# Two-layer token-mixing trunk with product-key expert lookup over 256 tokens

A Trainium2 kernel in Tile, and a series of changes to it. Each change is traced through the code, then its result is given.

Each of two layers runs `mix` (recurrence, attention and retention, each projected from the same normalized tokens) and then `peer`, which picks 16 experts per head by product keys and sums their outputs into `xs`. The large projections and the expert matmuls run on `hi`/`lo` float32r pairs; PSUM tiles have the tags `acc`, `tr` and `hd`. In `peer` the tile `Gt` has 104 slots of 256 tokens; `hid(a)` writes slot `a % CG`, `wbuild` multiplies 64 rows by their gate weights, and `p_split` and `ymm` consume them. Until `hid` reaches them, the upper slots also hold the regions handed out by `early`: `keyT`, `qs`, `scs` and the `topk` buffers. `Side` interleaves generators with the main loop: `adv` grants time, only the front generator is stepped, and semaphores for the resulting data dependences follow from the order in which the code issues accesses.

## The inputs

The reference program's inputs, by name, type and shape:

~~~text
x: float32 [1, 256, 1024]
ln1_w: float32 [2, 1024]
w_in: float32 [2, 1024, 2304]
ret_log_decay: float32 [2, 2, 4]
ret_gn_w: float32 [2, 256]
lru_conv_w: float32 [2, 4, 256]
lru_conv_b: float32 [2, 256]
lru_gate_w: float32 [2, 2, 2, 4, 64, 64]
lru_gate_b: float32 [2, 2, 2, 256]
lru_lambda: float32 [2, 2, 256]
attn_q_norm: float32 [2, 64]
attn_k_norm: float32 [2, 64]
w_out: float32 [2, 1024, 1024]
ln2_w: float32 [2, 1024]
peer_wq: float32 [2, 1024, 2048]
peer_keys: float32 [2, 8, 2, 128, 128]
peer_u: float32 [2, 16384, 1024]
peer_v: float32 [2, 16384, 1024]
lnf_w: float32 [1024]
~~~

## The kernel

This version passes the check below.

~~~python
from contextlib import ExitStack
import numpy as np
import concourse.bass as bass
import concourse.tile as tile
from concourse import mybir
from concourse._compat import with_exitstack
F32 = mybir.dt.float32
F32R = mybir.dt.float32r
BF16 = mybir.dt.bfloat16
U32 = mybir.dt.uint32
AF = mybir.ActivationFunctionType
ALU = mybir.AluOpType
AX = mybir.AxisListType
PSUM = bass.MemoryType.PSUM
P = 128
D = 1024
T = 256
NT = 2
DEPTH = 2
EPS = 1e-6
ND = D // P
RH = 4
HD = 64
NK = 128
PH = 8
TOPK = 16
MUL, ADD, SUB, POW, EQ = ALU.mult, ALU.add, ALU.subtract, ALU.pow, ALU.is_equal
BIG = 3.0e38
GC = 0.7978845608028654
GA = 0.044715
SW = 64
CG = 104
NR = 11
TB = 8
VP = (0, 1)
UP = (0, 1)
B_H0, B_H1, B_Y0 = 2.2, 2.4, 2.0
LAG = 8.0
def constants():
    f = np.float32
    ident = np.eye(P, dtype=f)
    t = np.arange(T, dtype=f)
    lin = np.linspace(0.0, 1.0, HD // 2, dtype=f)
    ret_inv = (f(1.0) / np.power(f(10000.0), lin, dtype=f)).astype(f)
    ang = (t[:, None] * ret_inv[None, :]).astype(f)
    ang = np.concatenate([ang, ang], -1)
    rc, rs = np.cos(ang).astype(f), np.sin(ang).astype(f)
    rs[:, :32] *= -1
    n = HD // 4
    ax_inv = np.power(f(10000.0), (-np.arange(n, dtype=f) / f(n)).astype(f), dtype=f)
    rows = (np.arange(T) // 64).astype(f)
    cols = (np.arange(T) % 64).astype(f)
    ar = (rows[:, None] * ax_inv[None]).astype(f)
    ac = (cols[:, None] * ax_inv[None]).astype(f)
    aa = np.concatenate([ar, ar, ac, ac], -1)
    acs, asn = np.cos(aa).astype(f), np.sin(aa).astype(f)
    asn[:, 0:16] *= -1
    asn[:, 32:48] *= -1
    rope = np.stack([rc, rs, acs, asn], 1).reshape(NT, P, 4, HD).transpose(1, 0, 2, 3)
    j = np.arange(T)[:, None]
    i = np.arange(T)[None, :]
    mn = np.stack([np.maximum(i - j, 0), np.maximum(j - i, 0)], 0).astype(f)
    mn = mn.reshape(2, NT, P, T).transpose(2, 0, 1, 3)
    iota = np.broadcast_to(np.arange(P, dtype=f), (P, P))
    return {
        "c_ident": np.ascontiguousarray(ident),
        "c_rope": np.ascontiguousarray(rope),
        "c_mn": np.ascontiguousarray(mn),
        "c_iota": np.ascontiguousarray(iota),
    }
class Side:
    def __init__(self):
        self.q = []
        self.debt = 0.0
    def add(self, gen):
        self.q.append(gen)
    def adv(self, us):
        self.debt += us
        while self.q and self.debt > 0:
            try:
                self.debt -= next(self.q[0])
            except StopIteration:
                self.q.pop(0)
        if not self.q:
            self.debt = 0.0
    def flush(self):
        self.adv(1e9)
@with_exitstack
def trunk(ctx, tc, x, ln1_w, w_in, ret_log_decay, ret_gn_w, lru_conv_w, lru_conv_b, lru_gate_w,
          lru_gate_b, lru_lambda, attn_q_norm, attn_k_norm, w_out, ln2_w, peer_wq, peer_kt,
          peer_ut, peer_v, lnf_w, c_ident, c_rope, c_mn, c_iota, out, layers=DEPTH, do_peer=True):
    nc = tc.nc
    V, A, G, TE = nc.vector, nc.scalar, nc.gpsimd, nc.tensor
    cp = ctx.enter_context(tc.tile_pool(name="cp", bufs=1))
    sp = ctx.enter_context(tc.tile_pool(name="sp", bufs=2))
    ps = ctx.enter_context(tc.tile_pool(name="ps", bufs=2, space=PSUM))
    side = Side()
    def acc_tile():
        return ps.tile([P, 512], F32, tag="acc", bufs=4, name="acc")
    def tr_tile():
        return ps.tile([P, 512], F32, tag="tr", bufs=2, name="tr")
    def hd_tile():
        return ps.tile([P, 512], F32, tag="hd", bufs=2, name="hd")
    def raw_tile():
        return sp.tile([P, D], F32, tag="raw", bufs=5, name="raw")
    def hl_tiles():
        return (sp.tile([P, D], F32R, tag="hi", bufs=3, name="hi"),
                sp.tile([P, D], F32R, tag="lo", bufs=3, name="lo"))
    def split(src, hi, lo, lo_eng=None):
        A.activation(hi, src, AF.Copy)
        (lo_eng or V).tensor_sub(lo, src, hi.bitcast(F32))
    xs = cp.tile([P, NT, D], F32, name="xs")
    nc.sync.dma_start(xs, x.rearrange("b (n p) d -> p (b n) d", p=P))
    ident = cp.tile([P, P], F32, name="ident")
    nc.scalar.dma_start(ident, c_ident)
    rope = cp.tile([P, NT, 4, HD], F32, name="rope")
    nc.scalar.dma_start(rope, c_rope)
    iota = cp.tile([P, P], F32, name="iota")
    nc.scalar.dma_start(iota, c_iota)
    mhalf = cp.tile([P, 32], F32, name="mhalf")
    V.memset(mhalf, -0.5)
    lg = cp.tile([P, DEPTH * 2 * RH], F32, name="lg")
    nc.scalar.dma_start(lg, ret_log_decay.rearrange("l d h -> (l d h)").unsqueeze(0)
                        .to_broadcast([P, DEPTH * 2 * RH]))
    def norm_rows(wrow, tt, dst):
        sq = raw_tile()
        st = sp.tile([P, 2], F32, tag="nst", bufs=4, name="nst")
        A.activation(sq, xs[:, tt], AF.Square, accum_out=st[:, 0:1])
        V.tensor_scalar(st[:, 1:2], st[:, 0:1], 1.0 / D, EPS, op0=MUL, op1=ADD)
        rs = sp.tile([P, 1], F32, tag="nrs", bufs=4, name="nrs")
        G.tensor_tensor(rs, st[:, 1:2], mhalf[:, :1], op=POW)
        V.scalar_tensor_tensor(dst, xs[:, tt], rs, wrow, op0=MUL, op1=MUL)
    def norm_T(w, hiT, loT):
        wb = raw_tile()
        nc.scalar.dma_start(wb, w.unsqueeze(0).to_broadcast([P, D]))
        for tt in range(NT):
            xn = raw_tile()
            norm_rows(wb, tt, xn)
            for hf in range(2):
                pt = tr_tile()
                for k in range(4):
                    c = hf * 4 + k
                    TE.transpose(pt[:, k * P:(k + 1) * P], xn[:, c * P:(c + 1) * P], ident)
                pv = pt.rearrange("p (k t) -> p k t", k=4)
                o = (slice(None), slice(hf * 4, hf * 4 + 4), slice(tt * P, (tt + 1) * P))
                split(pv, hiT[o], loT[o])
    def three(o, lh, ll, rh, rl, first, last, skip=False):
        TE.matmul(o, lh, rh, start=first, stop=False, skip_group_check=skip)
        TE.matmul(o, lh, rl, start=False, stop=False, skip_group_check=skip)
        TE.matmul(o, ll, rh, start=False, stop=last, skip_group_check=skip)
    hT = cp.tile([P, ND, T], F32R, name="hT")
    lT = cp.tile([P, ND, T], F32R, name="lT")
    iotT = cp.tile([P, P, TB], BF16, name="iotT")
    pcol = cp.tile([P, 2, DEPTH * 11], F32, name="pcol")
    hgb = cp.tile([P, 2, DEPTH, 4], F32, name="hgb")
    c2 = cp.tile([P, 2, DEPTH, 2], F32, name="c2")
    def setup():
        V.tensor_copy(iotT, iota.unsqueeze(2).to_broadcast([P, P, TB]))
        prow = cp.tile([P, 2 * P], F32, name="prow")
        V.memset(prow, 0.0)
        for l in range(DEPTH):
            nc.scalar.dma_start(prow[l * NR:l * NR + 4], lru_conv_w[l])
            nc.scalar.dma_start(prow[l * NR + 4:l * NR + 5], lru_conv_b[l:l + 1])
            nc.scalar.dma_start(prow[l * NR + 5:l * NR + 9], lru_gate_b[l].rearrange("a b c -> (a b) c"))
            nc.scalar.dma_start(prow[l * NR + 9:l * NR + 11], lru_lambda[l])
        for ct in range(2):
            pt = tr_tile()
            TE.transpose(pt[:, :P], prow[:, ct * P:(ct + 1) * P], ident)
            V.tensor_copy(pcol[:, ct], pt[:, :DEPTH * NR])
        NL = 2 * DEPTH * 2
        lam = cp.tile([P, 2, DEPTH, 2], F32, name="lam")
        for l in range(DEPTH):
            V.tensor_copy(lam[:, :, l], pcol[:, :, l * NR + 9:l * NR + 11])
            V.tensor_scalar(hgb[:, :, l], pcol[:, :, l * NR + 5:l * NR + 9], 0.5, None, op0=MUL)
        lamf = lam.rearrange("p a b c -> p (a b c)")
        lt = [cp.tile([P, NL], F32, name=f"lt{i}") for i in range(5)]
        V.scalar_tensor_tensor(lt[0], lamf, -1.0, lamf, op0=MUL, op1=ALU.max)
        A.activation(lt[1], lt[0], AF.Exp, scale=-1.0)
        V.tensor_scalar(lt[2], lt[1], 2.0, None, op0=ADD)
        V.reciprocal(lt[2], lt[2])
        V.tensor_mul(lt[1], lt[1], lt[2])
        V.tensor_mul(lt[2], lt[1], lt[1])
        V.memset(lt[3], 1.0 / 15.0)
        for c in (13, 11, 9, 7, 5, 3, 1):
            V.tensor_mul(lt[3], lt[3], lt[2])
            V.tensor_scalar(lt[3], lt[3], 1.0 / c, None, op0=ADD)
        V.scalar_tensor_tensor(lt[3], lt[3], 2.0, lt[1], op0=MUL, op1=MUL)
        V.tensor_scalar(lt[4], lamf, -1.0, 0.0, op0=MUL, op1=ALU.max)
        V.tensor_add(lt[3], lt[3], lt[4])
        V.tensor_scalar(c2.rearrange("p a b c -> p (a b c)"), lt[3], 2.0, None, op0=MUL)
    def mix(l, mp, ms):
        mixH = mp.tile([P, ND, T], F32R, name="mixH")
        mixL = mp.tile([P, ND, T], F32R, name="mixL")
        gwt = mp.tile([P, 2, 4, P], F32, name="gwt")
        G.memset(gwt, 0.0)
        gsrc = lru_gate_w[l].rearrange("d g n k m -> n k (d g) m")
        for n in range(4):
            q = (n % 2) * 64
            nc.scalar.dma_start(gwt[q:q + 64, n // 2, :, q:q + 64], gsrc[n])
        qkw = mp.tile([P, 2, HD], F32, name="qkw")
        nc.scalar.dma_start(qkw[:, 0], attn_q_norm[l:l + 1].to_broadcast([P, HD]))
        nc.scalar.dma_start(qkw[:, 1], attn_k_norm[l:l + 1].to_broadcast([P, HD]))
        gnw = mp.tile([P, 256], F32, name="gnw")
        nc.scalar.dma_start(gnw, ret_gn_w[l:l + 1].to_broadcast([P, 256]))
        mnt = mp.tile([P, 2, NT, T], F32, tag="hh", name="mnt")
        nc.scalar.dma_start(mnt, c_mn)
        norm_T(ln1_w[l], hT, lT)
        if l == 0:
            setup()
        acw = mp.tile([P, NT, 2, HD], F32, name="acw")
        asw = mp.tile([P, NT, 2, HD], F32, name="asw")
        qk4 = qkw.rearrange("p q (r s e) -> p q r s e", r=2, s=2)
        for tt in range(NT):
            G.tensor_mul(acw[:, tt], qkw, rope[:, tt, 2].unsqueeze(1).to_broadcast([P, 2, HD]))
            as4 = asw[:, tt].rearrange("p q (r s e) -> p q r s e", r=2, s=2)
            rs4 = rope[:, tt, 3].rearrange("p (r s e) -> p r s e", r=2, s=2)
            for s in range(2):
                G.tensor_mul(as4[:, :, :, s], qk4[:, :, :, 1 - s],
                             rs4[:, :, s].unsqueeze(1).to_broadcast([P, 2, 2, 16]))
        V.tensor_scalar(gnw, gnw, 0.5, None, op0=MUL)
        dec = mp.tile([P, RH, NT, T], F32, name="dec")
        for h in range(RH):
            tmp = ms.tile([P, NT, T], F32, tag="aro", name="dtmp")
            fw = lg[:, (l * 2) * RH + h:(l * 2) * RH + h + 1]
            bw = lg[:, (l * 2 + 1) * RH + h:(l * 2 + 1) * RH + h + 1]
            V.tensor_scalar(tmp, mnt[:, 1], bw, None, op0=MUL)
            V.scalar_tensor_tensor(tmp, mnt[:, 0], fw, tmp, op0=MUL, op1=ADD)
            A.activation(dec[:, h], tmp, AF.Exp)
        xpad = mp.tile([P, 2, T + 4], F32, name="xpad")
        gb = mp.tile([P, 2, T], F32, name="gb")
        V.memset(xpad, 0.0)
        pl = [acc_tile() for _ in range(2)]
        for d2 in range(ND // 2):
            raw = raw_tile()
            nc.sync.dma_start(raw.rearrange("p (k c) -> p k c", k=2),
                              w_in[l, d2 * 2 * P:(d2 + 1) * 2 * P, 1024:1536].rearrange("(k p) c -> p k c", p=P))
            hi, lo = hl_tiles()
            split(raw, hi, lo, G if d2 % 2 else V)
            for k in range(2):
                d = d2 * 2 + k
                for c in range(4):
                    s = slice(k * 512 + c * P, k * 512 + (c + 1) * P)
                    three(pl[c // 2][:, (c % 2) * T:(c % 2 + 1) * T], hi[:, s], lo[:, s], hT[:, d], lT[:, d],
                          d == 0 and c % 2 == 0, d == ND - 1, skip=True)
        A.activation(xpad[:, :, 2:2 + T], pl[0].rearrange("p (c t) -> p c t", c=2), AF.Copy)
        V.tensor_copy(gb, pl[1].rearrange("p (c t) -> p c t", c=2))
        def lru():
            xc = mp.tile([P, 2, T], F32, tag="xc", name="xc")
            for ct in range(2):
                w = lambda j: pcol[:, ct, l * NR + j:l * NR + j + 1]
                V.tensor_scalar(xc[:, ct], xpad[:, ct, 0:T], w(0), w(4), op0=MUL, op1=ADD)
                for j in range(1, 4):
                    V.scalar_tensor_tensor(xc[:, ct], xpad[:, ct, j:j + T], w(j), xc[:, ct], op0=MUL, op1=ADD)
                yield 1.6
            th = mp.tile([P, 2, 2, 2, T], F32, name="th")
            for ct in range(2):
                for dr in range(2):
                    pg = hd_tile()
                    for g in range(2):
                        TE.matmul(pg[:, g * T:(g + 1) * T], gwt[:, ct, dr * 2 + g], xc[:, ct],
                                  start=g == 0, stop=True, skip_group_check=True)
                    for g in range(2):
                        A.activation(th[:, g, dr, ct], pg[:, g * T:(g + 1) * T], AF.Tanh, scale=0.5,
                                     bias=hgb[:, ct, l, dr * 2 + g:dr * 2 + g + 1])
                    yield 0.5
            tm = mp.tile([P, 2, 2, T], F32, tag="tm", name="tm")
            for ct in range(2):
                for dr in range(2):
                    A.activation(tm[:, dr, ct], th[:, 0, dr, ct], AF.Tanh, scale=c2[:, ct, l, dr:dr + 1],
                                 bias=c2[:, ct, l, dr:dr + 1])
            yield 0.5
            rr = mp.tile([P, 2, 2, T], F32, tag="rr", name="rr")
            V.tensor_scalar(rr, tm, 1.0, None, op0=ADD)
            V.reciprocal(rr, rr)
            yield 1.5
            sq = mp.tile([P, 2, 2, T], F32, tag="lsq", name="lsq")
            A.activation(sq, tm, AF.Sqrt)
            aa = tm
            for dr in range(2):
                V.scalar_tensor_tensor(th[:, 1, dr], th[:, 1, dr], 1.0, xc, op0=ADD, op1=MUL)
            yield 1.2
            V.tensor_mul(th[:, 1], th[:, 1], rr)
            V.tensor_scalar(aa, rr, 2.0, -1.0, op0=MUL, op1=ADD)
            yield 1.8
            V.tensor_mul(th[:, 1], th[:, 1], sq)
            yield 1.2
            hh = mp.tile([P, 2, 2, T], F32, tag="hh", name="hh")
            for ct in range(2):
                V.tensor_tensor_scan(hh[:, 0, ct], aa[:, 0, ct], th[:, 1, 0, ct], 0.0, op0=MUL, op1=ADD)
                V.tensor_tensor_scan(hh[:, 1, ct][:, ::-1], aa[:, 1, ct][:, ::-1], th[:, 1, 1, ct][:, ::-1], 0.0,
                                     op0=MUL, op1=ADD)
                yield 0.8
            u = mp.tile([P, 2, T], F32, tag="gu", name="gu")
            A.activation(u, gb, AF.Square)
            V.tensor_scalar(u, u, GC * GA, GC, op0=MUL, op1=ADD)
            G.tensor_mul(u, u, gb)
            A.activation(u, u, AF.Tanh)
            V.scalar_tensor_tensor(u, u, 1.0, gb, op0=ADD, op1=MUL)
            yield 1.0
            V.tensor_add(hh[:, 0], hh[:, 0], hh[:, 1])
            V.scalar_tensor_tensor(u, u, 0.5, hh[:, 0], op0=MUL, op1=MUL)
            split(u, mixH[:, 2:4], mixL[:, 2:4])
            yield 1.8
        side.add(lru())
        pa = [[acc_tile() for _ in range(2)] for _ in range(NT)]
        for d in range(ND):
            raw = raw_tile()
            nc.sync.dma_start(raw[:, :768], w_in[l, d * P:(d + 1) * P, 1536:2304])
            hi, lo = hl_tiles()
            split(raw[:, :768], hi[:, :768], lo[:, :768], G)
            for tt in range(NT):
                t = slice(tt * P, (tt + 1) * P)
                three(pa[tt][0], hT[:, d, t], lT[:, d, t], hi[:, :512], lo[:, :512], d == 0, d == ND - 1)
                three(pa[tt][1][:, :256], hT[:, d, t], lT[:, d, t], hi[:, 512:768], lo[:, 512:768],
                      d == 0, d == ND - 1)
            side.adv(1.5)
        qk = mp.tile([P, NT, 10, HD], F32, name="qk")
        vt = mp.tile([P, NT, P], F32, name="vt")
        for tt in range(NT):
            A.activation(qk[:, tt, 0:8], pa[tt][0].rearrange("p (h e) -> p h e", e=HD), AF.Copy)
            A.activation(qk[:, tt, 8:10], pa[tt][1][:, 0:128].rearrange("p (h e) -> p h e", e=HD), AF.Copy)
            V.tensor_copy(vt[:, tt], pa[tt][1][:, 128:256])
        qT = mp.tile([P, 4, T], F32, name="qT")
        kT = mp.tile([P, 2, T], F32, name="kT")
        srq = mp.tile([P, NT, 10], F32, name="srq")
        pr = mp.tile([P, NT, 8, T], F32, name="pr")
        def att():
            for tt in range(NT):
                sqt = ms.tile([P, 10, HD], F32, tag="art", name="asq")
                A.activation(sqt, qk[:, tt], AF.Square)
                ss = ms.tile([P, 10], F32, tag="ass", name="ass")
                V.tensor_reduce(ss, sqt, axis=AX.X, op=ADD)
                V.tensor_scalar(ss, ss, 1.0 / HD, EPS, op0=MUL, op1=ADD)
                G.tensor_tensor(srq[:, tt], ss, mhalf[:, :10], op=POW)
                ro = ms.tile([P, 10, HD], F32, tag="aro", name="aro")
                rt = ms.tile([P, 10, HD], F32, tag="art", name="art")
                for a, b, w in ((0, 8, 0), (8, 10, 1)):
                    V.tensor_mul(ro[:, a:b], qk[:, tt, a:b],
                                 acw[:, tt, w].unsqueeze(1).to_broadcast([P, b - a, HD]))
                    x5 = qk[:, tt, a:b].rearrange("p h (r s e) -> p h r s e", r=2, s=2)
                    r5 = rt[:, a:b].rearrange("p h (r s e) -> p h r s e", r=2, s=2)
                    s5 = asw[:, tt, w].rearrange("p (r s e) -> p r s e", r=2, s=2)
                    for s in range(2):
                        V.tensor_mul(r5[:, :, :, s], x5[:, :, :, 1 - s],
                                     s5[:, :, s].unsqueeze(1).to_broadcast([P, b - a, 2, 16]))
                yield 2.5
                V.tensor_add(ro, ro, rt)
                k2 = ms.tile([P, 2, 2, HD], F32, tag="k2", name="k2")
                for o in range(2):
                    V.tensor_mul(k2[:, :, o], ro[:, 8:10], srq[:, tt, 8:10].unsqueeze(2).to_broadcast([P, 2, HD]))
                V.tensor_scalar(srq[:, tt], srq[:, tt], HD ** -0.5, None, op0=MUL)
                t = slice(tt * P, (tt + 1) * P)
                pt = tr_tile()
                for c in range(4):
                    TE.transpose(pt[:, c * P:(c + 1) * P], ro[:, 2 * c:2 * c + 2].rearrange("p h e -> p (h e)"), ident)
                V.tensor_copy(qT[:, :, t], pt.rearrange("p (c t) -> p c t", c=4))
                pt = tr_tile()
                for c in range(2):
                    TE.transpose(pt[:, c * P:(c + 1) * P], k2[:, c].rearrange("p o e -> p (o e)"), ident)
                V.tensor_copy(kT[:, :, t], pt[:, :2 * P].rearrange("p (c t) -> p c t", c=2))
                yield 2.5
            sm = mp.tile([P, NT, 8, 4], F32, name="sm")
            for tt in range(NT):
                for c2_ in range(2):
                    pe = [hd_tile(), hd_tile()]
                    for cc in range(2):
                        for o in range(2):
                            q = o * 64
                            TE.matmul(pe[o][:, cc * T:(cc + 1) * T],
                                      qT[q:q + 64, 2 * c2_ + cc, tt * P:(tt + 1) * P], kT[q:q + 64, c2_, :],
                                      start=cc == 0, stop=True, skip_group_check=True)
                    for o in range(2):
                        hs = slice(4 * c2_ + o, 4 * c2_ + o + 3, 2)
                        V.tensor_reduce(sm[:, tt, hs, 0:1], pe[o].rearrange("p (o t) -> p o t", o=2), axis=AX.X,
                                        op=ALU.max)
                        V.scalar_tensor_tensor(sm[:, tt, hs, 1], sm[:, tt, hs, 0], -1.0, srq[:, tt, hs],
                                               op0=MUL, op1=MUL)
                        for cc in range(2):
                            h = 4 * c2_ + 2 * cc + o
                            A.activation(pr[:, tt, h], pe[o][:, cc * T:(cc + 1) * T], AF.Exp,
                                         scale=srq[:, tt, h:h + 1], bias=sm[:, tt, h, 1:2],
                                         accum_out=sm[:, tt, h, 2:3])
                        V.reciprocal(sm[:, tt, hs, 3], sm[:, tt, hs, 2])
                        for cc in range(2):
                            h = 4 * c2_ + 2 * cc + o
                            V.tensor_scalar(pr[:, tt, h], pr[:, tt, h], sm[:, tt, h, 3:4], None, op0=MUL)
                        yield 1.5
            for c in range(4):
                pT = ms.tile([P, 2, NT, T], F32, tag="pT", name="pT")
                for o in range(2):
                    pt = tr_tile()
                    for jt in range(NT):
                        for it in range(NT):
                            TE.transpose(pt[:, (jt * 2 + it) * P:(jt * 2 + it + 1) * P],
                                         pr[:, it, 2 * c + o, jt * P:(jt + 1) * P], ident)
                    (A.copy if o else V.tensor_copy)(pT[:, o], pt.rearrange("p (j t) -> p j t", j=2))
                po = hd_tile()
                g = (c // 2) * HD
                for jt in range(NT):
                    for o in range(2):
                        TE.matmul(po[o * HD:(o + 1) * HD, :T], vt[:, jt, g:g + HD], pT[:, o, jt],
                                  start=jt == 0, stop=jt == 1)
                split(po[:, :T], mixH[:, 4 + c], mixL[:, 4 + c])
                yield 1.2
        side.add(att())
        pr4 = [[acc_tile() for _ in range(2)] for _ in range(NT)]
        for d in range(ND):
            raw = raw_tile()
            nc.sync.dma_start(raw, w_in[l, d * P:(d + 1) * P, 0:1024])
            hi, lo = hl_tiles()
            split(raw, hi, lo, G)
            for tt in range(NT):
                t = slice(tt * P, (tt + 1) * P)
                for hf in range(2):
                    o = slice(hf * 512, (hf + 1) * 512)
                    three(pr4[tt][hf], hT[:, d, t], lT[:, d, t], hi[:, o], lo[:, o], d == 0, d == ND - 1)
            side.adv(1.5)
        rqk = mp.tile([P, NT, 8, HD], F32, tag="rr", name="rqk")
        rv = mp.tile([P, NT, 256], F32, tag="lsq", name="rv")
        rg = mp.tile([P, NT, 256], F32, tag="gu", name="rg")
        for tt in range(NT):
            A.activation(rqk[:, tt], pr4[tt][0].rearrange("p (h e) -> p h e", e=HD), AF.Copy)
            V.tensor_copy(rg[:, tt], pr4[tt][1][:, 256:512])
            A.activation(rv[:, tt], pr4[tt][1][:, 0:256], AF.Copy)
        def ret():
            rT = mp.tile([P, 4, T], F32, tag="tm", name="rT")
            gg = mp.tile([P, NT, 256], F32, tag="xc", name="gg")
            for tt in range(NT):
                ro = ms.tile([P, 8, HD], F32, tag="aro", name="rro")
                rt = ms.tile([P, 8, HD], F32, tag="art", name="rrt")
                V.tensor_mul(ro, rqk[:, tt], rope[:, tt, 0].unsqueeze(1).to_broadcast([P, 8, HD]))
                for s in range(2):
                    a, b = slice(s * 32, s * 32 + 32), slice((1 - s) * 32, (1 - s) * 32 + 32)
                    V.tensor_mul(rt[:, :, a], rqk[:, tt, :, b],
                                 rope[:, tt, 1, a].unsqueeze(1).to_broadcast([P, 8, 32]))
                V.tensor_add(ro, ro, rt)
                pt = tr_tile()
                for c in range(4):
                    TE.transpose(pt[:, c * P:(c + 1) * P], ro[:, 2 * c:2 * c + 2].rearrange("p h e -> p (h e)"), ident)
                A.activation(rT[:, :, tt * P:(tt + 1) * P], pt.rearrange("p (c t) -> p c t", c=4), AF.Copy)
                A.activation(gg[:, tt], rg[:, tt], AF.Tanh, scale=0.5)
                yield 2.5
            for tt in range(NT):
                V.scalar_tensor_tensor(gg[:, tt], gg[:, tt], 1.0, rg[:, tt], op0=ADD, op1=MUL)
                V.tensor_mul(gg[:, tt], gg[:, tt], gnw)
            yield 1.2
            sd = dec
            for h in range(RH):
                q = (h % 2) * 64
                pp = hd_tile()
                for jt in range(NT):
                    TE.matmul(pp[:, jt * T:(jt + 1) * T], rT[q:q + 64, 2 + h // 2, jt * P:(jt + 1) * P],
                              rT[q:q + 64, h // 2, :], start=jt == 0, stop=True, skip_group_check=True)
                V.scalar_tensor_tensor(sd[:, h], pp.rearrange("p (j t) -> p j t", j=2), HD ** -0.5, dec[:, h],
                                       op0=MUL, op1=MUL)
                yield 0.7
            oT = ms.tile([P, 2, T], F32, tag="k2", name="oT")
            for c in range(2):
                po = hd_tile()
                for jt in range(NT):
                    for o in range(2):
                        h = (2 * c + o) * HD
                        TE.matmul(po[o * HD:(o + 1) * HD, :T], rv[:, jt, h:h + HD], sd[:, 2 * c + o, jt],
                                  start=jt == 0, stop=jt == 1)
                A.activation(oT[:, c], po[:, :T], AF.Copy)
                yield 0.3
            for it in range(NT):
                po = tr_tile()
                for c in range(2):
                    TE.transpose(po[:, c * P:(c + 1) * P], oT[:, c, it * P:(it + 1) * P], ident)
                sqt = ms.tile([P, RH, HD], F32, tag="rsq", name="rsq")
                ov = po[:, :256].rearrange("p (h e) -> p h e", e=HD)
                A.activation(sqt, ov, AF.Square)
                ss = ms.tile([P, 2, RH], F32, tag="rss", name="rss")
                V.tensor_reduce(ss[:, 0], sqt, axis=AX.X, op=ADD)
                V.tensor_scalar(ss[:, 0], ss[:, 0], 1.0 / HD, EPS, op0=MUL, op1=ADD)
                G.tensor_tensor(ss[:, 1], ss[:, 0], mhalf[:, :RH], op=POW)
                V.tensor_mul(sqt, ov, ss[:, 1].unsqueeze(2).to_broadcast([P, RH, HD]))
                V.tensor_mul(sqt, sqt, gg[:, it].rearrange("p (h e) -> p h e", e=HD))
                pt = hd_tile()
                for c in range(2):
                    TE.transpose(pt[:, c * P:(c + 1) * P], sqt[:, 2 * c:2 * c + 2].rearrange("p h e -> p (h e)"), ident)
                pv = pt[:, :2 * P].rearrange("p (c t) -> p c t", c=2)
                t = slice(it * P, (it + 1) * P)
                split(pv, mixH[:, 0:2, t], mixL[:, 0:2, t])
                yield 1.5
        side.add(ret())
        side.flush()
        pw = [[acc_tile() for _ in range(2)] for _ in range(NT)]
        order = (2, 3, 4, 5, 6, 7, 0, 1)
        for n, c in enumerate(order):
            raw = raw_tile()
            nc.sync.dma_start(raw, w_out[l, c * P:(c + 1) * P])
            hi, lo = hl_tiles()
            split(raw, hi, lo, G if n % 2 else V)
            for tt in range(NT):
                t = slice(tt * P, (tt + 1) * P)
                for hf in range(2):
                    o = slice(hf * 512, (hf + 1) * 512)
                    three(pw[tt][hf], mixH[:, c, t], mixL[:, c, t], hi[:, o], lo[:, o], n == 0, n == ND - 1)
        for tt in range(NT):
            for hf in range(2):
                o = slice(hf * 512, (hf + 1) * 512)
                V.tensor_add(xs[:, tt, o], xs[:, tt, o], pw[tt][hf])
    def peer(l, pp):
        Gt = pp.tile([P, CG, T], F32, name="Gt")
        Gf = Gt.rearrange("p a t -> p (a t)")
        ga = pp.tile([P, 3, NT, PH, TOPK], F32, name="ga")
        fvs = pp.tile([P, NT, PH, TOPK], F32, name="fvs")
        gT = pp.tile([P, 5, T], BF16, name="gT")
        end = [CG * T]
        def early(n):
            end[0] -= n
            assert end[0] >= SW * T
            return Gf[:, end[0]:end[0] + n]
        tmp = []
        for _ in range(2):
            tmp.append(dict(sv=early(64), si=early(64).bitcast(U32), sif=early(64), cand=early(512),
                            fi=early(32).bitcast(U32), ij=early(64).bitcast(U32), ijf=early(64), eq=early(512)))
        scs = early(16 * NK * 2).rearrange("p (n k e) -> p n k e", n=NT, k=16)
        qs = early(1024).rearrange("p (k t) -> p k t", k=4)
        keyT = early(2048).rearrange("p (k n) -> p k n", k=16)
        assert end[0] >= SW * T
        norm_T(ln2_w[l], hT, lT)
        nc.scalar.dma_start(keyT.rearrange("p k n -> p (k n)"), peer_kt[l])
        tog = [0]
        def topk(tt, b):
            t_ = tmp[tog[0] % 2]
            tog[0] += 1
            sv = t_["sv"].rearrange("p (k e) -> p k e", k=4)
            si = t_["si"].rearrange("p (k e) -> p k e", k=4)
            sif = t_["sif"].rearrange("p (k e) -> p k e", k=4)
            for k in range(4):
                s = scs[:, tt, b * 4 + k]
                V.max(out=sv[:, k, 0:8], in_=s)
                V.max_index(out=si[:, k, 0:8], in_max=sv[:, k, 0:8], in_values=s)
                V.match_replace(out=s, in_to_replace=sv[:, k, 0:8], in_values=s, imm_value=-BIG)
                V.max(out=sv[:, k, 8:16], in_=s)
                V.max_index(out=si[:, k, 8:16], in_max=sv[:, k, 8:16], in_values=s)
                yield 1.0
            V.tensor_copy(sif, si)
            cand = t_["cand"].rearrange("p (h a b) -> p h a b", h=2, a=TOPK)
            hs = slice(b * 2, b * 2 + 2)
            for h in range(2):
                V.tensor_tensor(cand[:, h], sv[:, 2 * h].unsqueeze(2).to_broadcast([P, TOPK, TOPK]),
                                sv[:, 2 * h + 1].unsqueeze(1).to_broadcast([P, TOPK, TOPK]), op=ADD)
            fi = t_["fi"].rearrange("p (h k) -> p h k", h=2)
            for h in range(2):
                cf = cand[:, h].rearrange("p a b -> p (a b)")
                fv = fvs[:, tt, b * 2 + h]
                V.max(out=fv[:, 0:8], in_=cf)
                V.max_index(out=fi[:, h, 0:8], in_max=fv[:, 0:8], in_values=cf)
                V.match_replace(out=cf, in_to_replace=fv[:, 0:8], in_values=cf, imm_value=-BIG)
                V.max(out=fv[:, 8:16], in_=cf)
                V.max_index(out=fi[:, h, 8:16], in_max=fv[:, 8:16], in_values=cf)
                yield 2.0
            ij = t_["ij"].rearrange("p (z h k) -> p z h k", z=2, h=2)
            ijf = t_["ijf"].rearrange("p (z h k) -> p z h k", z=2, h=2)
            V.tensor_scalar(ij[:, 0], fi, 4, None, op0=ALU.logical_shift_right)
            V.tensor_scalar(ij[:, 1], fi, 15, None, op0=ALU.bitwise_and)
            V.tensor_copy(ijf, ij)
            eq = t_["eq"].rearrange("p (h k i) -> p h k i", h=2, k=TOPK)
            for z in range(2):
                V.tensor_tensor(eq, ijf[:, z].unsqueeze(3).to_broadcast([P, 2, TOPK, TOPK]),
                                iota[:, :TOPK].unsqueeze(1).unsqueeze(1).to_broadcast([P, 2, TOPK, TOPK]), op=EQ)
                for h in range(2):
                    V.tensor_mul(eq[:, h], eq[:, h],
                                 sif[:, 2 * h + z].unsqueeze(1).to_broadcast([P, TOPK, TOPK]))
                V.tensor_reduce(ga[:, z, tt, hs], eq, axis=AX.X, op=ADD)
                yield 2.0
        def gates():
            ge = pp.tile([P, NT, PH, TOPK], F32, tag="ge", bufs=1, name="ge")
            gs = pp.tile([P, NT, PH], F32, tag="gs", bufs=1, name="gs")
            for tt in range(NT):
                V.tensor_sub(ge[:, tt], fvs[:, tt], fvs[:, tt, :, 0:1].to_broadcast([P, PH, TOPK]))
            yield LAG
            with tc.issue_after(at[0].ins):
                A.activation(ge, ge, AF.Exp)
            V.tensor_reduce(gs, ge, axis=AX.X, op=ADD)
            V.reciprocal(gs, gs)
            for tt in range(NT):
                V.tensor_mul(ga[:, 2, tt], ge[:, tt], gs[:, tt].unsqueeze(2).to_broadcast([P, PH, TOPK]))
            yield 4.0
        def turn():
            for z in range(3):
                pt = hd_tile()
                for tt in range(NT):
                    TE.transpose(pt[:, tt * P:(tt + 1) * P], ga[:, z, tt].rearrange("p h k -> p (h k)"), ident)
                V.tensor_copy(gT[:, z], pt[:, :T])
                if z == 2:
                    r = pp.tile([P, T], F32, tag="gr", bufs=1, name="gr")
                    V.tensor_sub(r, pt[:, :T], gT[:, 2])
                    V.tensor_copy(gT[:, 3], r)
                    V.tensor_sub(r, r, gT[:, 3])
                    V.tensor_copy(gT[:, 4], r)
                yield 0.5
        sa = Side()
        for b in range(4):
            pq = [acc_tile() for _ in range(2)]
            for d2 in range(4):
                raw = raw_tile()
                nc.sync.dma_start(raw.rearrange("p (k c) -> p k c", k=2),
                                  peer_wq[l, d2 * 2 * P:(d2 + 1) * 2 * P, b * 512:(b + 1) * 512]
                                  .rearrange("(k p) c -> p k c", p=P))
                hi, lo = hl_tiles()
                split(raw, hi, lo, G)
                for k in range(2):
                    d = d2 * 2 + k
                    for c in range(4):
                        s = slice(k * 512 + c * P, k * 512 + (c + 1) * P)
                        o = pq[c // 2][:, (c % 2) * T:(c % 2 + 1) * T]
                        first, last = d == 0 and c % 2 == 0, d == ND - 1
                        three(o, hi[:, s], lo[:, s], hT[:, d], lT[:, d], first, last, skip=True)
                sa.adv(2.4)
            for c in range(2):
                A.activation(qs[:, 2 * c:2 * c + 2], pq[c].rearrange("p (k t) -> p k t", k=2), AF.Copy)
            for tt in (1, 0):
                pt = hd_tile()
                for k in range(4):
                    TE.matmul(pt[:, k * NK:(k + 1) * NK], qs[:, k, tt * P:(tt + 1) * P], keyT[:, b * 4 + k],
                              start=k == 0, stop=True, skip_group_check=True)
                A.activation(scs[:, tt, b * 4:b * 4 + 4], pt.rearrange("p (k n) -> p k n", k=4), AF.Copy)
            sa.add(topk(1, b))
        def wbuild(a0):
            segs = []
            a = a0
            while a < a0 + SW:
                n = min(a0 + SW - a, CG - a % CG)
                segs.append((a - a0, n, a % CG))
                a += n
            for t0 in range(0, T, TB):
                t = slice(t0, t0 + TB)
                ob = pp.tile([P, P, TB], BF16, tag="ob", bufs=2, name="ob")
                oe = pp.tile([P, SW, TB], BF16, tag="oe", bufs=2, name="oe")
                oa = []
                V.tensor_tensor(ob, iotT, gT[:, 1, t].unsqueeze(1).to_broadcast([P, P, TB]), op=EQ)
                V.tensor_tensor(oe, iotT[:, a0:a0 + SW],
                                gT[:, 0, t].unsqueeze(1).to_broadcast([P, SW, TB]), op=EQ)
                for z in range(3):
                    o = pp.tile([P, SW, TB], BF16, tag="oa", bufs=6, name="oa")
                    oa.append(o)
                    V.tensor_mul(o, oe, gT[:, 2 + z, t].unsqueeze(1).to_broadcast([P, SW, TB]))
                yield 1.95
                pt = tr_tile()
                for k in range(TB):
                    for z in range(3):
                        TE.matmul(pt[:, k * SW:(k + 1) * SW], ob[:, :, k], oa[z][:, :, k],
                                  start=k == 0 and z == 0, stop=z == 2, skip_group_check=True)
                pv = pt.rearrange("p (k a) -> p a k", a=SW)
                for o, n, slot in segs:
                    g = Gt[:, slot:slot + n, t]
                    V.tensor_mul(g, g, pv[:, o:o + n])
                yield 0.65
        py = [[acc_tile() for _ in range(2)] for _ in range(NT)]
        uT = {}
        at = [None]
        def u_prep(a):
            raw = raw_tile()
            nc.sync.dma_start(raw, peer_ut[l, a])
            hi, lo = hl_tiles()
            split(raw, hi, lo, G if a < SW or UP[a % len(UP)] else V)
            uT[a] = hi, lo
        def hid(a):
            hi, lo = uT.pop(a)
            ph = hd_tile()
            for d in range(ND):
                o = slice(d * P, (d + 1) * P)
                three(ph[:, :T], hi[:, o], lo[:, o], hT[:, d], lT[:, d], d == 0, d == ND - 1)
            at[0] = A.activation(Gt[:, a % CG], ph[:, :T], AF.Gelu_apprx_tanh)
        vs = {}
        def v_prep(a):
            raw = raw_tile()
            nc.sync.dma_start(raw, peer_v[l, a * P:(a + 1) * P])
            hi, lo = hl_tiles()
            split(raw, hi, lo, G if VP[a % len(VP)] else V)
            vs[a] = hi, lo
        pq4 = {}
        def p_split(a):
            ph = pp.tile([P, T], F32R, tag="ph", bufs=3, name="ph")
            pl = pp.tile([P, T], F32R, tag="pl", bufs=3, name="pl")
            split(Gt[:, a % CG], ph, pl)
            pq4[a] = ph, pl
        def ymm(a):
            vh, vl = vs.pop(a)
            ph, pl = pq4.pop(a)
            for tt in range(NT):
                t = slice(tt * P, (tt + 1) * P)
                for hf in range(2):
                    o = slice(hf * 512, (hf + 1) * 512)
                    three(py[tt][hf], ph[:, t], pl[:, t], vh[:, o], vl[:, o], a == 0, a == NK - 1)
        for b in range(4):
            sa.add(topk(0, b))
        sa.add(gates())
        sa.add(turn())
        def hid_step(a):
            if a + 1 < NK:
                u_prep(a + 1)
            hid(a)
        def y_step(a):
            if a + 1 < NK:
                v_prep(a + 1)
            if (a + 2) % SW > 1 and a + 2 < NK:
                p_split(a + 2)
            ymm(a)
        def y_first(a):
            p_split(a)
            p_split(a + 1)
        u_prep(0)
        for a in range(CG):
            if a == SW:
                sa.flush()
                sa.add(wbuild(0))
            hid_step(a)
            sa.adv(B_H0 if a < SW else B_H1)
        sa.flush()
        v_prep(0)
        y_first(0)
        for a in range(SW):
            y_step(a)
            if CG + a < NK:
                hid_step(CG + a)
                if CG + a == NK - 1:
                    sa.add(wbuild(SW))
            else:
                sa.adv(B_Y0)
        sa.flush()
        y_first(SW)
        for a in range(SW, NK):
            y_step(a)
        for tt in range(NT):
            for hf in range(2):
                o = slice(hf * 512, (hf + 1) * 512)
                V.tensor_add(xs[:, tt, o], xs[:, tt, o], py[tt][hf])
    for l in range(layers):
        with tc.tile_pool(name=f"mp{l}", bufs=1) as mp, tc.tile_pool(name=f"ms{l}", bufs=2) as ms:
            mix(l, mp, ms)
        if do_peer:
            with tc.tile_pool(name=f"pp{l}", bufs=1) as pp:
                peer(l, pp)
    wb = raw_tile()
    nc.scalar.dma_start(wb, lnf_w.unsqueeze(0).to_broadcast([P, D]))
    for tt in range(NT):
        o = raw_tile()
        norm_rows(wb, tt, o)
        nc.sync.dma_start(out[0, tt * P:(tt + 1) * P], o)
_INS = ["x", "ln1_w", "w_in", "ret_log_decay", "ret_gn_w", "lru_conv_w", "lru_conv_b", "lru_gate_w",
        "lru_gate_b", "lru_lambda", "attn_q_norm", "attn_k_norm", "w_out", "ln2_w", "peer_wq", "peer_kt",
        "peer_ut", "peer_v", "lnf_w"]
def lay(inputs):
    a = {n: np.asarray(v) for n, v in inputs.items()}
    a["peer_kt"] = a["peer_keys"].transpose(0, 4, 1, 2, 3).reshape(DEPTH, P, 2 * PH * NK)
    a["peer_ut"] = a["peer_u"].reshape(DEPTH, NK, NK, ND, P).transpose(0, 1, 4, 3, 2).reshape(DEPTH, NK, P, D)
    every = {n: np.ascontiguousarray(a[n]) for n in _INS}
    every.update(constants())
    return every
def kernel(**inputs):
    import concourse.bacc as _bacc
    from concourse.bass_utils import run_bass_kernel_spmd as _run
    nc = _bacc.Bacc("TRN2", target_bir_lowering=False, num_devices=1)
    arrays, args = {}, []
    for name, a in lay(inputs).items():
        arrays[f"in_{name}_dram"] = a
        args.append(nc.dram_tensor(f"in_{name}_dram", a.shape, mybir.dt.from_np(a.dtype), kind="ExternalInput").ap())
    args.append(nc.dram_tensor("out_0_dram", (1, T, D), F32, kind="ExternalOutput").ap())
    with tile.TileContext(nc) as tc:
        trunk(tc, *args)
    r = _run(nc, [arrays], core_ids=[0])
    return r.results[0]["out_0_dram"]
~~~

## The check

Each version is built for the chip and then run in the instruction-level simulator with its race detector on. The run must end, and the outputs must be finite and agree with the reference within bounds. A version can fail by a data race (a PSUM bank conflict among them), a semaphore race, a deadlock, NaN or inf, wrong values, a read of memory that it has not written, or a refusal by the build. The simulator fills memory that was never written with NaN and refuses most reads of bytes that still belong to an earlier tile. Tile gives a tile its slot at its first write; tiles of one tag take their slots in the order in which the code first writes them, while other ready work may be reordered; a deadlock over slots is found when the kernel is built.

## Change 1, to the kernel above

~~~diff
--- before.py
+++ after.py
@@ -568,19 +568,15 @@
                                  sif[:, 2 * h + z].unsqueeze(1).to_broadcast([P, TOPK, TOPK]))
                 V.tensor_reduce(ga[:, z, tt, hs], eq, axis=AX.X, op=ADD)
                 yield 2.0
-        def gates():
-            ge = pp.tile([P, NT, PH, TOPK], F32, tag="ge", bufs=1, name="ge")
-            gs = pp.tile([P, NT, PH], F32, tag="gs", bufs=1, name="gs")
-            for tt in range(NT):
-                V.tensor_sub(ge[:, tt], fvs[:, tt], fvs[:, tt, :, 0:1].to_broadcast([P, PH, TOPK]))
-            yield LAG
-            with tc.issue_after(at[0].ins):
-                A.activation(ge, ge, AF.Exp)
+        def gates(tt):
+            ge = pp.tile([P, PH, TOPK], F32, tag="ge", bufs=1, name="ge")
+            gs = pp.tile([P, PH], F32, tag="gs", bufs=1, name="gs")
+            V.tensor_sub(ge, fvs[:, tt], fvs[:, tt, :, 0:1].to_broadcast([P, PH, TOPK]))
+            A.activation(ge, ge, AF.Exp)
             V.tensor_reduce(gs, ge, axis=AX.X, op=ADD)
             V.reciprocal(gs, gs)
-            for tt in range(NT):
-                V.tensor_mul(ga[:, 2, tt], ge[:, tt], gs[:, tt].unsqueeze(2).to_broadcast([P, PH, TOPK]))
-            yield 4.0
+            V.tensor_mul(ga[:, 2, tt], ge, gs.unsqueeze(2).to_broadcast([P, PH, TOPK]))
+            yield 0.9
         def turn():
             for z in range(3):
                 pt = hd_tile()
@@ -653,7 +649,6 @@
                 yield 0.65
         py = [[acc_tile() for _ in range(2)] for _ in range(NT)]
         uT = {}
-        at = [None]
         def u_prep(a):
             raw = raw_tile()
             nc.sync.dma_start(raw, peer_ut[l, a])
@@ -666,7 +661,7 @@
             for d in range(ND):
                 o = slice(d * P, (d + 1) * P)
                 three(ph[:, :T], hi[:, o], lo[:, o], hT[:, d], lT[:, d], d == 0, d == ND - 1)
-            at[0] = A.activation(Gt[:, a % CG], ph[:, :T], AF.Gelu_apprx_tanh)
+            A.activation(Gt[:, a % CG], ph[:, :T], AF.Gelu_apprx_tanh)
         vs = {}
         def v_prep(a):
             raw = raw_tile()
@@ -690,7 +685,9 @@
                     three(py[tt][hf], ph[:, t], pl[:, t], vh[:, o], vl[:, o], a == 0, a == NK - 1)
         for b in range(4):
             sa.add(topk(0, b))
-        sa.add(gates())
+        sa.add(gates(1))
+        sa.add(gates(0))
+        sa.add(iter((LAG,)))
         sa.add(turn())
         def hid_step(a):
             if a + 1 < NK:
~~~

The change runs `gates` once per token tile with smaller `ge` and `gs` tiles, drops the `issue_after` edge on the `Exp`, and queues `LAG` as its own entry before `turn`. Two things are to be checked: whether the second `gates` call can take the single slots of `ge` and `gs` without a circular wait, and whether both halves of `ga[:, 2]` are written from finished `fvs` before `turn` transposes them.

`ge` and `gs` have `bufs=1`. `sa.add(gates(1))` stands before `sa.add(gates(0))`, and `Side.adv` steps only `self.q[0]` until `StopIteration`, so all of `gates(1)` is issued before `gates(0)` begins. The second `ge` is first written by `V.tensor_sub`, the second `gs` by `V.tensor_reduce`. Both slots are freed by the first call's `V.tensor_mul` into `ga[:, 2, tt]`, which needs only the first call's own `ge` and `gs`. Each slot wait points at an earlier instruction, so no circle forms.

Four `topk(tt, b)` calls fill `fvs[:, tt]`, two heads each, which makes all eight heads. All eight generators enter the queue before both `gates`, and each `V.tensor_sub` reads `fvs[:, tt]`, so it waits for those writes. `gates(1)` writes `ga[:, 2, 1]`, `gates(0)` writes `ga[:, 2, 0]`. `iter((LAG,))` yields 8.0 and issues nothing. `turn` comes last, so its transposes read two finished halves. `Exp` stays between its neighbours through `ge` itself.

Verdict: it passes the check.

Result: the version passed the check.

## Change 2, on top of change 1

~~~diff
--- before.py
+++ after.py
@@ -520,7 +520,7 @@
         scs = early(16 * NK * 2).rearrange("p (n k e) -> p n k e", n=NT, k=16)
         qs = early(1024).rearrange("p (k t) -> p k t", k=4)
         keyT = early(2048).rearrange("p (k n) -> p k n", k=16)
-        assert end[0] >= SW * T
+        free = end[0] // T
         norm_T(ln2_w[l], hT, lT)
         nc.scalar.dma_start(keyT.rearrange("p k n -> p (k n)"), peer_kt[l])
         tog = [0]
@@ -577,7 +577,9 @@
             V.reciprocal(gs, gs)
             V.tensor_mul(ga[:, 2, tt], ge, gs.unsqueeze(2).to_broadcast([P, PH, TOPK]))
             yield 0.9
+        turned = [False]
         def turn():
+            turned[0] = True
             for z in range(3):
                 pt = hd_tile()
                 for tt in range(NT):
@@ -689,6 +691,7 @@
         sa.add(gates(0))
         sa.add(iter((LAG,)))
         sa.add(turn())
+        sa.add(wbuild(0))
         def hid_step(a):
             if a + 1 < NK:
                 u_prep(a + 1)
~~~

The change queues `wbuild(0)` in `sa` right after `turn`, keeps the existing code at `a == SW`, replaces the assert on `end[0]` with a variable `free`, and adds a flag `turned`. Two things are to be checked: whether every slot of `Gt` that `wbuild(0)` multiplies has been written by `hid` before that multiply, and whether each of those slots is multiplied by its weights exactly once.

Each `topk` yields 12.0 in all, so the eight cost 96; two `gates` add 1.8, `LAG` 8.0 and `turn` 1.5. `wbuild(0)` therefore starts at 107.3, and its first `V.tensor_mul(g, g, pv[:, o:o + n])` comes once 109.25 is exceeded. The `sa.adv(2.4)` calls of `b` 1 to 3 grant 28.8, and each `hid_step` below `SW` grants 2.2. After `hid_step(36)` the grant is 28.8 + 37 × 2.2 = 110.2, so the multiply is issued there.

For `a0` = 0 the only segment is slots 0 to 63, and `g` is read as well as written. `hid` has issued slots 0 to 36. The `early` regions begin at 16704, in slot 65, so they wrote none of the others. Slots 37 to 63 are read before their first write, which is ordered behind this read.

At `a == SW` the kept `sa.add(wbuild(0))` queues a second build, so weights would also be applied twice. That fault comes at step 64; the unwritten read comes after step 36.

Verdict: it reads memory that it has not written, or goes out of bounds.

Result: the version read memory that it had not written, or went out of bounds.

~~~text
RuntimeError: Attempt to read data for sbuf tensor Gt_1200 (id: 175) accessed memory that's potentially conflicting with
  - xpad_227 (line 229, id: 47)
  - gb_228 (line 230, id: 48)
  - th_421 (line 255, id: 71)
  - lsq_486 (line 276, id: 80)
  - qk_550 (line 317, 
~~~

## Change 3, on top of change 1

This one passes the check and is taken as given; some later changes start from it.

~~~diff
--- before.py
+++ after.py
@@ -520,7 +520,6 @@
         scs = early(16 * NK * 2).rearrange("p (n k e) -> p n k e", n=NT, k=16)
         qs = early(1024).rearrange("p (k t) -> p k t", k=4)
         keyT = early(2048).rearrange("p (k n) -> p k n", k=16)
-        assert end[0] >= SW * T
         norm_T(ln2_w[l], hT, lT)
         nc.scalar.dma_start(keyT.rearrange("p k n -> p (k n)"), peer_kt[l])
         tog = [0]
~~~

## Change 4, on top of change 3

~~~diff
--- before.py
+++ after.py
@@ -35,7 +35,6 @@
 VP = (0, 1)
 UP = (0, 1)
 B_H0, B_H1, B_Y0 = 2.2, 2.4, 2.0
-LAG = 8.0
 def constants():
     f = np.float32
     ident = np.eye(P, dtype=f)
@@ -530,7 +529,7 @@
             si = t_["si"].rearrange("p (k e) -> p k e", k=4)
             sif = t_["sif"].rearrange("p (k e) -> p k e", k=4)
             for k in range(4):
-                s = scs[:, tt, b * 4 + k]
+                s = scs[:, 1 - tt, b * 4 + k]
                 V.max(out=sv[:, k, 0:8], in_=s)
                 V.max_index(out=si[:, k, 0:8], in_max=sv[:, k, 0:8], in_values=s)
                 V.match_replace(out=s, in_to_replace=sv[:, k, 0:8], in_values=s, imm_value=-BIG)
@@ -614,7 +613,7 @@
                 for k in range(4):
                     TE.matmul(pt[:, k * NK:(k + 1) * NK], qs[:, k, tt * P:(tt + 1) * P], keyT[:, b * 4 + k],
                               start=k == 0, stop=True, skip_group_check=True)
-                A.activation(scs[:, tt, b * 4:b * 4 + 4], pt.rearrange("p (k n) -> p k n", k=4), AF.Copy)
+                A.activation(scs[:, 1 - tt, b * 4:b * 4 + 4], pt.rearrange("p (k n) -> p k n", k=4), AF.Copy)
             sa.add(topk(1, b))
         def wbuild(a0):
             segs = []
@@ -635,12 +634,12 @@
                     o = pp.tile([P, SW, TB], BF16, tag="oa", bufs=6, name="oa")
                     oa.append(o)
                     V.tensor_mul(o, oe, gT[:, 2 + z, t].unsqueeze(1).to_broadcast([P, SW, TB]))
-                yield 1.95
                 pt = tr_tile()
                 for k in range(TB):
                     for z in range(3):
                         TE.matmul(pt[:, k * SW:(k + 1) * SW], ob[:, :, k], oa[z][:, :, k],
                                   start=k == 0 and z == 0, stop=z == 2, skip_group_check=True)
+                yield 1.95
                 pv = pt.rearrange("p (k a) -> p a k", a=SW)
                 for o, n, slot in segs:
                     g = Gt[:, slot:slot + n, t]
@@ -686,7 +685,6 @@
             sa.add(topk(0, b))
         sa.add(gates(1))
         sa.add(gates(0))
-        sa.add(iter((LAG,)))
         sa.add(turn())
         def hid_step(a):
             if a + 1 < NK:
@@ -702,12 +700,10 @@
             p_split(a)
             p_split(a + 1)
         u_prep(0)
+        sa.add(wbuild(0))
         for a in range(CG):
-            if a == SW:
-                sa.flush()
-                sa.add(wbuild(0))
             hid_step(a)
-            sa.adv(B_H0 if a < SW else B_H1)
+            sa.adv(B_H0)
         sa.flush()
         v_prep(0)
         y_first(0)
~~~

The change swaps the halves of `scs`, drops `LAG`, moves a yield in `wbuild` behind its matmuls, and queues `wbuild(0)` before the `hid` loop in place of the flush at `a == SW`. Two things are to be checked: whether `topk` is finished with the `early` regions before `hid` overwrites them, and whether `hid` has written every `Gt` slot that `wbuild(0)` multiplies before that multiply.

Writer and reader both use `scs[:, 1 - tt, ...]`, so `topk` finds its own tile's scores. The `early` regions start at 16704, in slot 65. The eight `topk` cost 96 in all, and the last part starts once 94 is exceeded. The `b` loop grants 28.8 and each `hid_step` 2.2, so after `hid_step(29)` the grant is 94.8 and that part is issued. `topk` is finished long before `hid(65)`.

`gates` add 1.8 and `turn` 1.5, so `wbuild(0)` starts at 99.3. After `hid_step(32)` the grant is 28.8 + 33 × 2.2 = 101.4. The first part, now including the matmuls, brings the cost to 101.25. Debt is still positive, so the same `adv` issues `V.tensor_mul(g, g, pv[:, o:o + n])`.

That `g` is `Gt` slots 0 to 63 for tokens 0 to 7, and only `hid(0)` to `hid(32)` have been issued. Slots 33 to 63 are read with nothing written in them. The later `hid` writes to those slots would also erase the products, a second fault that follows this read.

Verdict: it reads memory that it has not written, or goes out of bounds.

Result: the version read memory that it had not written, or went out of bounds.

~~~text
RuntimeError: Attempt to read data for sbuf tensor Gt_1200 (id: 175) accessed memory that's potentially conflicting with
  - dec_210 (line 220, id: 42)
  - xpad_227 (line 228, id: 47)
  - gb_228 (line 229, id: 48)
  - th_421 (line 254, id: 71)
  - lsq_486 (line 275, 
~~~

## Change 5, on top of change 3

~~~diff
--- before.py
+++ after.py
@@ -35,7 +35,6 @@
 VP = (0, 1)
 UP = (0, 1)
 B_H0, B_H1, B_Y0 = 2.2, 2.4, 2.0
-LAG = 8.0
 def constants():
     f = np.float32
     ident = np.eye(P, dtype=f)
@@ -518,6 +517,7 @@
             tmp.append(dict(sv=early(64), si=early(64).bitcast(U32), sif=early(64), cand=early(512),
                             fi=early(32).bitcast(U32), ij=early(64).bitcast(U32), ijf=early(64), eq=early(512)))
         scs = early(16 * NK * 2).rearrange("p (n k e) -> p n k e", n=NT, k=16)
+        free = end[0] // T, (end[0] + 16 * NK) // T
         qs = early(1024).rearrange("p (k t) -> p k t", k=4)
         keyT = early(2048).rearrange("p (k n) -> p k n", k=16)
         norm_T(ln2_w[l], hT, lT)
@@ -530,7 +530,7 @@
             si = t_["si"].rearrange("p (k e) -> p k e", k=4)
             sif = t_["sif"].rearrange("p (k e) -> p k e", k=4)
             for k in range(4):
-                s = scs[:, tt, b * 4 + k]
+                s = scs[:, 1 - tt, b * 4 + k]
                 V.max(out=sv[:, k, 0:8], in_=s)
                 V.max_index(out=si[:, k, 0:8], in_max=sv[:, k, 0:8], in_values=s)
                 V.match_replace(out=s, in_to_replace=sv[:, k, 0:8], in_values=s, imm_value=-BIG)
@@ -635,12 +635,12 @@
                     o = pp.tile([P, SW, TB], BF16, tag="oa", bufs=6, name="oa")
                     oa.append(o)
                     V.tensor_mul(o, oe, gT[:, 2 + z, t].unsqueeze(1).to_broadcast([P, SW, TB]))
-                yield 1.95
                 pt = tr_tile()
                 for k in range(TB):
                     for z in range(3):
                         TE.matmul(pt[:, k * SW:(k + 1) * SW], ob[:, :, k], oa[z][:, :, k],
                                   start=k == 0 and z == 0, stop=z == 2, skip_group_check=True)
+                yield 1.95
                 pv = pt.rearrange("p (k a) -> p a k", a=SW)
                 for o, n, slot in segs:
                     g = Gt[:, slot:slot + n, t]
@@ -682,11 +682,15 @@
                 for hf in range(2):
                     o = slice(hf * 512, (hf + 1) * 512)
                     three(py[tt][hf], ph[:, t], pl[:, t], vh[:, o], vl[:, o], a == 0, a == NK - 1)
+        done = [False]
+        def mark():
+            done[0] = True
+            yield 0.0
+        sa.add(mark())
         for b in range(4):
             sa.add(topk(0, b))
         sa.add(gates(1))
         sa.add(gates(0))
-        sa.add(iter((LAG,)))
         sa.add(turn())
         def hid_step(a):
             if a + 1 < NK:
@@ -703,11 +707,13 @@
             p_split(a + 1)
         u_prep(0)
         for a in range(CG):
-            if a == SW:
+            while a >= free[0] and not done[0]:
+                sa.adv(1.0)
+            if a == free[1]:
                 sa.flush()
                 sa.add(wbuild(0))
             hid_step(a)
-            sa.adv(B_H0 if a < SW else B_H1)
+            sa.adv(B_H0 if a < free[1] else B_H1)
         sa.flush()
         v_prep(0)
         y_first(0)
~~~

The change indexes `scs` by `1 - tt` in `topk`, drops `LAG`, moves a yield in `wbuild`, and replaces the flush at `SW` by waits at `free[0]` and `free[1]`. Two things are to be checked: whether `topk` for a tile reads the half of `scs` that the `AF.Copy` fills for it, and whether each half is fully read before `hid` overwrites its slots of `Gt`.

The `b` loop still stores with `A.activation(scs[:, tt, b * 4:b * 4 + 4], ...)`, while `topk` now takes `s = scs[:, 1 - tt, b * 4 + k]`. Both halves for `b` are stored by `for tt in (1, 0):` before `sa.add(topk(1, b))`, so the data read is finished. It belongs to the other tile: `topk(1, b)` ranks the scores of tokens 0 to 127 and `topk(0, b)` those of 128 to 255. Their outputs still go to `fvs[:, tt]` and `ga[:, z, tt, hs]`.

Half 0 spans 19776 to 21824, so `free` is (77, 85). `mark` stands behind the four `topk(1, b)`, and the loop at `free[0]` waits for it. `sa.flush()` at slot 85 comes before `hid` touches half 1 or the `tmp` buffers. No half is overwritten early.

`turn` places `ga[:, z, tt]` in columns `tt * P` onward. `wbuild` therefore multiplies token p's activations by the experts and gates chosen for token 128 + p, and the reverse. The sums added to `xs` are finite and wrong.

Verdict: it gives wrong values.

Result: the version gave wrong values.

~~~text
output 0 (1, 256, 1024): relative error 3.751e-01 (under 2e-2 is asked for); farthest at (0, 238, 988): -6.019494533538818 for 8.563575744628906
~~~

## Change 6, to the kernel above

~~~diff
--- before.py
+++ after.py
@@ -574,8 +574,7 @@
             for tt in range(NT):
                 V.tensor_sub(ge[:, tt], fvs[:, tt], fvs[:, tt, :, 0:1].to_broadcast([P, PH, TOPK]))
             yield LAG
-            with tc.issue_after(at[0].ins):
-                A.activation(ge, ge, AF.Exp)
+            A.activation(ge, ge, AF.Exp)
             V.tensor_reduce(gs, ge, axis=AX.X, op=ADD)
             V.reciprocal(gs, gs)
             for tt in range(NT):
@@ -653,7 +652,6 @@
                 yield 0.65
         py = [[acc_tile() for _ in range(2)] for _ in range(NT)]
         uT = {}
-        at = [None]
         def u_prep(a):
             raw = raw_tile()
             nc.sync.dma_start(raw, peer_ut[l, a])
@@ -666,7 +664,7 @@
             for d in range(ND):
                 o = slice(d * P, (d + 1) * P)
                 three(ph[:, :T], hi[:, o], lo[:, o], hT[:, d], lT[:, d], d == 0, d == ND - 1)
-            at[0] = A.activation(Gt[:, a % CG], ph[:, :T], AF.Gelu_apprx_tanh)
+            A.activation(Gt[:, a % CG], ph[:, :T], AF.Gelu_apprx_tanh)
         vs = {}
         def v_prep(a):
             raw = raw_tile()
~~~

The change issues the `Exp` in `gates` without `issue_after` and deletes the `at` list that recorded the latest `Gelu_apprx_tanh` activation. Two things are to be checked: whether the `Exp` on `ge` stays ordered after both `tensor_sub` writes and before the `tensor_reduce` without that edge, and whether the result is right wherever the scheduler places the `Exp` among the activations of `hid`.

Two `V.tensor_sub` calls write `ge[:, 0]` and `ge[:, 1]`. `A.activation(ge, ge, AF.Exp)` reads and rewrites the whole tile, and `V.tensor_reduce(gs, ge, axis=AX.X, op=ADD)` reads it. These accesses are issued in that order on one tile, so the data dependences from both subtractions to `Exp`, and from `Exp` to the reduction, are tracked and given semaphores. `tc.issue_after(at[0].ins)` only added a scheduling edge behind one `Gelu_apprx_tanh`; no operand of `gates` rests on it.

The activations of `hid` read their `ph` tile and write `Gt[:, a % CG]`, while `Exp` touches only `ge`, so they commute. The Trainium skill's page "ScalarE: Activation LUTs" states that a compiler pass puts a table load before every activation that needs one, so another position alters loads and not values. `sa.flush()` at `a == SW` still makes sure that `gates` and `turn` are issued before `wbuild(0)` is queued.

The definition, the assignment and the one use of `at` go together, so no line refers to a missing name.

Verdict: it passes the check.

Result: the version passed the check.

## Change 7, on top of change 3

~~~diff
--- before.py
+++ after.py
@@ -520,6 +520,7 @@
         scs = early(16 * NK * 2).rearrange("p (n k e) -> p n k e", n=NT, k=16)
         qs = early(1024).rearrange("p (k t) -> p k t", k=4)
         keyT = early(2048).rearrange("p (k n) -> p k n", k=16)
+        free = end[0] // T
         norm_T(ln2_w[l], hT, lT)
         nc.scalar.dma_start(keyT.rearrange("p k n -> p (k n)"), peer_kt[l])
         tog = [0]
@@ -576,7 +577,9 @@
             V.reciprocal(gs, gs)
             V.tensor_mul(ga[:, 2, tt], ge, gs.unsqueeze(2).to_broadcast([P, PH, TOPK]))
             yield 0.9
+        turned = [False]
         def turn():
+            turned[0] = True
             for z in range(3):
                 pt = hd_tile()
                 for tt in range(NT):
@@ -703,11 +706,10 @@
             p_split(a + 1)
         u_prep(0)
         for a in range(CG):
-            if a == SW:
-                sa.flush()
-                sa.add(wbuild(0))
+            while a == free and not turned[0]:
+                sa.adv(1.0)
             hid_step(a)
-            sa.adv(B_H0 if a < SW else B_H1)
+            sa.adv(B_H0 if not turned[0] else B_H1)
         sa.flush()
         v_prep(0)
         y_first(0)
~~~

The change removes the flush and the `sa.add(wbuild(0))` at `a == SW`, and instead advances `sa` at `a == free` until `turn` has set `turned[0]`. Two things are to be checked: whether every access to the `early` regions is issued before `hid` overwrites them from slot `free` on, and whether every slot of `Gt` is multiplied by its gate weights before `p_split` reads it.

`end[0]` after `keyT` is 16704, so `free` is 65. The eight `topk` cost 96, and their last part starts once 94 is exceeded. The `b` loop grants 28.8 and each `hid_step` 2.2, which makes 94.8 after `hid_step(29)`. `keyT` and `qs` are last read in the `b` loop. `turned[0]` is set when `turn` starts, behind every `topk` and `gates`, and the loop at `a == free` insists on it. The `early` regions are safe.

The weights enter `Gt` through `V.tensor_mul(g, g, pv[:, o:o + n])` in `wbuild`. The diff deletes `sa.add(wbuild(0))`; the remaining call is `sa.add(wbuild(SW))`, queued at `CG + a == NK - 1`. With `a0` = 64 its segments are slots 64 to 103 and slots 0 to 23, which by then hold rows 104 to 127.

Rows 0 to 63 go straight from `Gelu_apprx_tanh` to `p_split`, first through `y_first(0)`. `ymm` adds all 8192 of their experts with weight one for every token, in place of the gate weights, so `xs` takes in wrong sums.

Verdict: it gives wrong values.

Result: the version gave wrong values.

~~~text
output 0 (1, 256, 1024): relative error 1.360e+00 (under 2e-2 is asked for); farthest at (0, 172, 746): 14.956843376159668 for -20.43787956237793
~~~
